# A change to a kernel

A Trainium2 kernel in Tile for eight cores. Each change is traced through the code before it is run; then its result is given, and at the end why.

## The inputs

From the reference program:

~~~python
D_MODEL = 1024
BATCH = 1
SEQ = 128
DEPTH = 2
DEC_BATCH = 1
DEC_SEQ = 1024
PAST_LEN = 128
GRID_W = 64
EPS = 1e-6
N_BRANCH = 3
FN_WIDTH = D_MODEL // 4
FN_GROUPS = 4
POOL_WINDOWS = (2, 4, 8, 16)
POOL_WIDTH = D_MODEL // 4
POOL_GC = POOL_WIDTH // len(POOL_WINDOWS)
N_HEADS = 8
QK_NOPE = D_MODEL // 16
QK_ROPE = D_MODEL // 32
V_DIM = D_MODEL // 16
Q_RANK = D_MODEL // 4
KV_RANK = D_MODEL // 8
ATT_WIDTH = N_HEADS * V_DIM
ROPE_THETA = 10000.0
Q_BLOCK = 128
IN_SIZES = (FN_WIDTH, FN_WIDTH, POOL_WIDTH, POOL_WIDTH, Q_RANK, KV_RANK, QK_ROPE, ATT_WIDTH, N_BRANCH * D_MODEL)
IN_WIDTH = sum(IN_SIZES)
kernel_name = "hybrid_fourier_pool_mla_diffusion_step"
_drawn_inputs = setup_float32
def setup_float32(seed: int = 0) -> dict:
    key = jax.random.key(0)
    ks = jax.random.split(key, 24)
    f32 = jnp.float32
    def nrm(k, shape, s):
        return jax.random.normal(k, shape, f32) * s
    return {
        'x_prompt': nrm(ks[0], (BATCH, SEQ, D_MODEL), 1.0),
        'x_sample': nrm(ks[1], (DEC_BATCH, DEC_SEQ, D_MODEL), 1.0),
        'cache_ckv': nrm(ks[2], (DEC_BATCH, DEPTH, PAST_LEN, KV_RANK), 1.0),
        'cache_krope': nrm(ks[3], (DEC_BATCH, DEPTH, PAST_LEN, QK_ROPE), 1.0),
        'c': nrm(ks[4], (DEC_BATCH, D_MODEL), 1.0),
        'c_ctx': nrm(ks[5], (D_MODEL,), 1.0),
        'norm_g': 1.0 + nrm(ks[6], (DEPTH, D_MODEL), 0.02),
        'w_mod': nrm(ks[7], (DEPTH, D_MODEL, 3 * D_MODEL), 0.5 * D_MODEL ** -0.5),
        'b_mod': nrm(ks[8], (DEPTH, 3 * D_MODEL), 0.01),
        'w_in': nrm(ks[9], (DEPTH, D_MODEL, IN_WIDTH), D_MODEL ** -0.5),
        'pool_w': nrm(ks[10], (DEPTH, len(POOL_WINDOWS), POOL_GC, POOL_GC), POOL_GC ** -0.5),
        'pool_scale': 1.0 + nrm(ks[11], (DEPTH, POOL_WIDTH), 0.02),
        'q_norm_g': 1.0 + nrm(ks[12], (DEPTH, Q_RANK), 0.02),
        'w_q_up': nrm(ks[13], (DEPTH, Q_RANK, N_HEADS * (QK_NOPE + QK_ROPE)), Q_RANK ** -0.5),
        'kv_norm_g': 1.0 + nrm(ks[14], (DEPTH, KV_RANK), 0.02),
        'w_kv_up': nrm(ks[15], (DEPTH, KV_RANK, N_HEADS * (QK_NOPE + V_DIM)), KV_RANK ** -0.5),
        'w_br_a': nrm(ks[16], (DEPTH, FN_WIDTH, D_MODEL), FN_WIDTH ** -0.5),
        'w_br_b': nrm(ks[17], (DEPTH, POOL_WIDTH, D_MODEL), POOL_WIDTH ** -0.5),
        'w_br_c': nrm(ks[18], (DEPTH, ATT_WIDTH, D_MODEL), ATT_WIDTH ** -0.5),
        'w_out': nrm(ks[19], (DEPTH, D_MODEL, D_MODEL), D_MODEL ** -0.5),
        'final_norm_g': 1.0 + nrm(ks[20], (D_MODEL,), 0.02),
    }
def setup_float32(seed=0):
    import zlib
    import numpy as np
    out = dict(_drawn_inputs(seed))
    spreads = {}
    factors = {'cache_ckv': 8.0,
     'cache_krope': 8.0,
     'norm_g': 2.944,
     'b_mod': 3.979,
     'pool_scale': 8.0,
     'q_norm_g': 8.0,
     'w_q_up': 2.746,
     'kv_norm_g': 2.918,
     'final_norm_g': 2.947}
    for name, (base, spread) in spreads.items():
        noise = np.random.default_rng([zlib.crc32(name.encode()), seed]).standard_normal(out[name].shape)
        drawn = base * np.exp(spread * noise) if base else spread * noise
        out[name] = __import__('jax').numpy.asarray(drawn.astype(out[name].dtype))
    for name, factor in factors.items():
        out[name] = (out[name] * factor).astype(out[name].dtype)
    return out
def setup_inputs():
    return {k: jnp.asarray(v).astype(jnp.bfloat16) for k, v in setup_float32(0).items()}
~~~

## The kernel

This version passes the check below.

~~~python
import numpy as np
import concourse.bass as bass
import concourse.tile as tile
from concourse import mybir
BF = mybir.dt.bfloat16
H = mybir.dt.float16
F32 = mybir.dt.float32
ALU = mybir.AluOpType
ACT = mybir.ActivationFunctionType
AX = mybir.AxisListType
ALL = [list(range(8))]
AXES = ("core_a", "core_b", "hbm")
D = 1024
NT = 144
PA, PB, PV, PE_, PC, PK = 0, 256, 512, 1032, 1288, 1416
PW = 1448
def input_shard_spec():
    return {
        "x_sample": (None, AXES, None),
        "x_prompt": (None, AXES, None),
        "w_mod": (None, None, AXES),
        "b_mod": (None, AXES),
    }
def _tables():
    bf = np.float16
    L, P = 1024, 128
    t = np.arange(L)
    W = 2048 + 32 + 512 + 512 + 64
    big = np.zeros((8, 128, W), np.float64)
    rope = np.zeros((8, 32, 2 * NT), np.float64)
    angP = 2 * np.pi * np.outer(np.arange(P), np.arange(P)) / P
    freqs = 10000.0 ** (-np.arange(0, 16, 2) / 16.0)
    def band(n, w):
        left = w // 2
        right = w - 1 - left
        m = np.zeros((n, n))
        for i in range(n):
            lo, hi = max(i - left, 0), min(i + right, n - 1)
            m[lo:hi + 1, i] = 1.0 / (hi - lo + 1)
            m[i, i] -= 1.0
        return m
    bs = [band(L, w) for w in (2, 4, 8, 16)]
    bp = [band(P, w) for w in (2, 4, 8, 16)]
    for r in range(8):
        own = np.arange(128) + r * 128
        ang = 2 * np.pi * np.outer(t, own) / L
        cs = np.concatenate([np.cos(ang), np.sin(ang)], axis=1) / np.sqrt(L)
        big[r, :, :2048] = cs.reshape(8, 128, 256).transpose(1, 0, 2).reshape(128, 2048)
        po = np.arange(16) + r * 16
        big[r, :, 2048:2080] = np.concatenate([np.cos(angP[:, po]), np.sin(angP[:, po])], axis=1) / np.sqrt(P)
        etok = np.concatenate([np.concatenate([np.arange(8), np.arange(120, 128)]) + R * 128 for R in range(8)])
        for w in range(4):
            big[r, :, 2080 + w * 128:2080 + (w + 1) * 128] = bs[w][own][:, own]
            e = bs[w][etok][:, own].copy()
            e[r * 16:(r + 1) * 16] = 0.0
            big[r, :, 2592 + w * 128:2592 + (w + 1) * 128] = e
            big[r, :, 3104 + w * 16:3104 + (w + 1) * 16] = bp[w][:, po]
        row, col = (own // 64).astype(np.float64), (own % 64).astype(np.float64)
        ar, ac = np.outer(freqs, row), np.outer(freqs, col)
        cos = np.concatenate([np.cos(ar), np.cos(ar), np.cos(ac), np.cos(ac)], axis=0)
        sin = np.concatenate([-np.sin(ar), np.sin(ar), -np.sin(ac), np.sin(ac)], axis=0)
        rope[r, :, 0:128] = cos
        rope[r, :, 128:NT] = 1.0
        rope[r, :, NT:NT + 128] = sin
    a64 = 2 * np.pi * np.outer(np.arange(64), np.arange(64)) / 64
    c64 = np.zeros((128, 256))
    for h in range(2):
        s = slice(h * 64, h * 64 + 64)
        c64[s, h * 64:h * 64 + 64] = np.cos(a64) / 8.0
        c64[s, 128 + h * 64:128 + h * 64 + 64] = -np.sin(a64) / 8.0
    ident = np.eye(128)
    const = np.concatenate([c64, ident, np.ones((128, 1))], axis=1)
    return big.astype(bf), rope.astype(bf), const.astype(bf)
def kernel(tc: tile.TileContext, ins: dict, outs: list) -> None:
    nc = tc.nc
    V, S, G, T = nc.vector, nc.scalar, nc.gpsimd, nc.tensor
    big_np, rope_np, const_np = _tables()
    big_d = nc.inline_tensor(big_np, name="tbl_big")
    rope_d = nc.inline_tensor(rope_np, name="tbl_rope")
    const_d = nc.inline_tensor(const_np, name="tbl_const")
    pid = nc.sync.partition_id()
    with tc.tile_pool(name="sb", bufs=1) as sb, tc.psum_pool(name="pp", bufs=1) as pp:
        def ps(shape, dtype=F32, tag="ps", bufs=6):
            return pp.tile(shape, dtype, tag=tag, bufs=bufs, name=tag)
        def mm(out, lhsT, rhs, start=True, stop=True):
            return T.matmul(out, lhsT, rhs, start=start, stop=stop)
        const = sb.tile([128, 385], H, name="const")
        crow = sb.tile([16, 128], BF, name="crow")
        vrow = sb.tile([34, 128], BF, name="vrow")
        xs = sb.tile([128, D], BF, name="xs")
        xp = sb.tile([16, D], BF, name="xp")
        bm = sb.tile([6, 2, 128], BF, name="bm")
        big = sb.tile([128, 3168], H, name="big")
        rope = sb.tile([128, 2 * NT], H, name="rope")
        inflight = []
        def load(out, in_):
            d = nc.sync.dma_start(out=out, in_=in_)
            if len(inflight) >= 3:
                tc.add_manual_dep(d.ins, inflight[-3].ins.name, mybir.DependencyInfo(mybir.DependencyClass.Sync, mybir.DependencyReason.DATA), reason="depth")
            inflight.append(d)
        NB = 10
        def wblk(src, ncols, name):
            t = sb.tile([128, 8, 512], BF, tag="wblk", bufs=NB, name=name)
            v = src.rearrange("(k p) c -> p k c", p=128)
            for k in (0, 4):
                load(t[:, k:k + 4, 0:ncols], v[:, k:k + 4, :])
            return t
        S.dma_start(out=crow[0:8, :], in_=ins["c"][0].rearrange("(k p) -> k p", p=128))
        nc.sync.dma_start(out=crow[8:16, :], in_=ins["c_ctx"][:].rearrange("(k p) -> k p", p=128))
        S.dma_start(out=const[:], in_=const_d[:, :])
        wm0 = wblk(ins["w_mod"][0], 384, "wm0")
        S.dma_start(out=xs[:], in_=ins["x_sample"][0])
        S.dma_start(out=xp[:], in_=ins["x_prompt"][0])
        for l in range(2):
            G.dma_start(out=bm[:, l, :], in_=ins["b_mod"][l].rearrange("(c f) -> c f", c=3).unsqueeze(1).broadcast_to([3, 2, 128]))
        G.dma_start(out=vrow[0:16, :], in_=ins["norm_g"][:, :].rearrange("l (k p) -> (l k) p", p=128))
        G.dma_start(out=vrow[16:24, :], in_=ins["final_norm_g"][:].rearrange("(k p) -> k p", p=128))
        G.dma_start(out=vrow[24:28, :], in_=ins["q_norm_g"][:, :].rearrange("l (k p) -> (l k) p", p=128))
        G.dma_start(out=vrow[28:32, :], in_=ins["pool_scale"][:, :].rearrange("l (k p) -> (l k) p", p=128))
        G.dma_start(out=vrow[32:34, :], in_=ins["kv_norm_g"][:, :])
        nc.sync.dma_start(out=rope[64:96, :], in_=rope_d[bass.ds(pid, 1), :, :].rearrange("o p f -> (o p) f"))
        c64 = const[:, 0:256].rearrange("p (a b) -> p a b", a=2)
        ident = const[:, 256:384]
        onec = const[:, 384:385]
        identb = sb.tile([128, 128], BF, name="identb")
        V.tensor_copy(identb[:], ident)
        identf = sb.tile([128, 128], F32, name="identf")
        V.tensor_copy(identf[:], ident)
        onesf = sb.tile([128, 128], F32, name="onesf")
        V.memset(onesf[:], 1.0)
        mhalf = sb.tile([128, 2], F32, name="mhalf")
        V.memset(mhalf[:], -0.5)
        ctx96 = sb.tile([128, 96], BF, name="ctx96")
        V.memset(ctx96[:], 0.0)
        pwbd = sb.tile([128, 2, 128], BF, name="pwbd")
        V.memset(pwbd[:], 0.0)
        pv = ps([128, 16], BF)
        T.transpose(pv[:], crow[:], identb[0:16, 0:16])
        cT = sb.tile([128, 16], F32, name="cT")
        V.tensor_copy(cT[:], pv[:])
        sct = sb.tile([128, 16], F32, name="sct")
        S.activation(sct[:], pv[:], ACT.Tanh, scale=0.5)
        V.scalar_tensor_tensor(sct[:], sct[:], 1.0, cT[:], ALU.add, ALU.mult)
        scb = sb.tile([128, 8, 2], BF, name="scb")
        V.tensor_scalar(scb[:].rearrange("p k v -> p v k"), sct[:].rearrange("p (v k) -> p v k", v=2), 0.5, None, ALU.mult)
        def mod_start(l, wm):
            pm = ps([128, 3, 2])
            for c in range(3):
                for k in range(8):
                    mm(pm[:, c, :], wm[:, k, c * 128:(c + 1) * 128], scb[:, k, :], k == 0, k == 7)
            mt = sb.tile([128, 6], F32, tag="mt", bufs=1, name="mt")
            V.tensor_copy(mt[:], pm[:].rearrange("p c v -> p (c v)"))
            p6 = ps([6, 128])
            T.transpose(p6[:], mt[:], identf[:])
            msend = sb.tile([6, 128], F32, tag="msend", bufs=1, name="msend")
            V.tensor_tensor(msend[:], p6[:], bm[:, l, :], ALU.add)
            mrecv = sb.tile([48, 128], F32, tag="mrecv", bufs=2, name="mrecv")
            with tc.collective(replica_groups=ALL, shared_outs=[mrecv[:]], sems=1) as cc:
                inc = cc.remote_dma_broadcast_einops(mrecv[:], msend[:], remote_sem=cc.sems[0], repeat="R p f -> S (R p) f")
                cc.wait_inc(cc.sems[0], inc, acquire=[mrecv[:]])
            return mrecv
        def mod_finish(l, mrecv):
            pt = ps([128, 48])
            T.transpose(pt[:], mrecv[:], identf[0:48, 0:48])
            modT = sb.tile([128, 2, 24], F32, tag="modT", bufs=2, name="modT")
            V.tensor_copy(modT[:], pt[:].rearrange("p (j v) -> p v j", v=2))
            A = sb.tile([128, 2, 8], F32, tag="Amod", bufs=2, name="Amod")
            for v in range(2):
                V.scalar_tensor_tensor(A[:, v, :], modT[:, v, 8:16], 1.0, vec[:, 8 * l:8 + 8 * l], ALU.add, ALU.mult)
            gq = sb.tile([128, 2, 8], F32, tag="gq", bufs=2, name="gq")
            G.tensor_scalar(gq[:], modT[:, :, 16:24], 0.25, None, ALU.mult)
            return A, modT, gq
        mr = [mod_start(0, wm0), None]
        win = [ins["w_in"][l] for l in range(2)]
        W = [{}, {}]
        def loads_a(l):
            w = W[l]
            w["C"] = wblk(win[l][:, 1024:1440], 416, "wC")
            w["ckl"] = sb.tile([128, 128], BF, tag="ckl", bufs=2, name="ckl")
            nc.sync.dma_start(out=w["ckl"][:], in_=ins["cache_ckv"][0, l])
            nc.sync.dma_start(out=ctx96[:, 64:96], in_=ins["cache_krope"][0, l])
            w["kv"] = sb.tile([128, 8, 2, 64], BF, tag="wkv", bufs=2, name="wkv")
            load(w["kv"][:], ins["w_kv_up"][l].rearrange("p (h e d) -> p h e d", h=8, e=2))
            w["A"] = wblk(win[l][:, 0:512], 512, "wA")
            w["B"] = wblk(win[l][:, 512:1024], 512, "wB")
            w["q"] = sb.tile([128, 2, 768], BF, tag="wq", bufs=1, name="wq")
            load(w["q"][:], ins["w_q_up"][l].rearrange("(k p) c -> p k c", p=128))
        def loads_b(l):
            w = W[l]
            w["D"] = wblk(win[l][:, 1440:1952], 512, "wD")
            w["G"] = []
            for i in range(6):
                w["G"].append(wblk(win[l][:, 1952 + 512 * i:1952 + 512 * (i + 1)], 512, f"wG{i}"))
                if l == 0 and i == 1:
                    load(big[:], big_d[bass.ds(pid, 1), :, :].rearrange("o p f -> (o p) f"))
                if i == 2:
                    for g in range(4):
                        e = g % 2
                        nc.sync.dma_start(out=pwbd[e * 64:e * 64 + 64, g // 2, e * 64:e * 64 + 64], in_=ins["pool_w"][l, g])
            if l == 0:
                w["mod1"] = wblk(ins["w_mod"][1], 384, "wm1")
            w["br"] = []
            for i in range(2):
                t = sb.tile([128, 8, 512], BF, tag="wblk", bufs=NB, name=f"wbr{i}")
                for nm, k0, k1 in (("w_br_a", 0, 2), ("w_br_b", 2, 4), ("w_br_c", 4, 8)):
                    load(t[:, k0:k1, :], ins[nm][l][:, i * 512:(i + 1) * 512].rearrange("(k p) c -> p k c", p=128))
                w["br"].append(t)
            w["o"] = [wblk(ins["w_out"][l][:, i * 512:(i + 1) * 512], 512, f"wo{i}") for i in range(2)]
        loads_a(0)
        stage = sb.tile([128, 112], H, name="stage")
        G.memset(stage[:], 0.0)
        sndK = sb.tile([128, 8, NT], H, name="sndK")
        G.memset(sndK[96:128], 1.0)
        sndV = sb.tile([128, 776], H, name="sndV")
        G.memset(sndV[:, 0:520], 1.0)
        sndP = sb.tile([16, PW], H, name="sndP")
        G.memset(sndP[:, PV:PV + 520], 1.0)
        kctx = sb.tile([128, 8, 128], H, name="kctx")
        G.memset(kctx[96:128], 1.0)
        vctx = sb.tile([128, 8, 65], H, name="vctx")
        G.memset(vctx[:], 1.0)
        qT = sb.tile([128, 8, NT], H, name="qT")
        hT = sb.tile([128, 8, NT], F32, name="hT")
        sq = sb.tile([128, 8, NT], H, name="sq")
        for half in range(2):
            gs = slice(half * 4, half * 4 + 4)
            pt = ps([128, 4, NT], BF)
            for j in range(4):
                k = half * 4 + j
                T.transpose(pt[:, j, 0:128], xs[:, k * 128:(k + 1) * 128], identb[:])
                T.transpose(pt[:, j, 128:NT], xp[:, k * 128:(k + 1) * 128], identb[0:16, 0:16])
            V.tensor_copy(hT[:, gs, :], pt[:])
            S.activation(sq[:, gs, :], pt[:], ACT.Square)
        pv = ps([128, 34], BF)
        T.transpose(pv[:], vrow[:], identb[0:34, 0:34])
        vec = sb.tile([128, 34], F32, name="vec")
        V.tensor_copy(vec[:], pv[:])
        def pss_mm(pss, sq, ks, nk):
            for j, (lo, hi) in enumerate(((0, 128), (16, 144))):
                for k in ks:
                    mm(pss[:, j:j + 1], sq[:, k, lo:hi], onec, k == 0, k == nk - 1)
        def norm_fin(pss, inv):
            ms = sb.tile([128, 2], F32, tag="ms", bufs=3, name="ms")
            V.tensor_scalar(ms[:], pss[:], inv, 1e-6, ALU.mult, ALU.add)
            rr = sb.tile([128, 2], F32, tag="rr", bufs=3, name="rr")
            G.tensor_tensor(rr[:], ms[:], mhalf[:], ALU.pow)
            dg = sb.tile([128, NT], F32, tag="dg", bufs=2, name="dg")
            V.tensor_scalar(dg[:, 0:128], identf[:], rr[:, 0:1], None, ALU.mult)
            V.tensor_scalar(dg[:, 128:NT], identf[:, 112:128], rr[:, 1:2], None, ALU.mult)
            return dg
        def norm_bc(dg):
            rb = ps([128, NT])
            mm(rb[:], onesf[:], dg[:])
            return rb
        def ctx_kv(l):
            w = W[l]
            pct = ps([128, 2, 128], BF)
            T.transpose(pct[:, 0, :], w["ckl"][:], identb[:])
            T.transpose(pct[0:96, 1, :], ctx96[:], identb[:])
            ckT = sb.tile([128, 128], H, tag="ckT", bufs=1, name="ckT")
            S.copy(ckT[:], pct[:, 0, :])
            S.copy(kctx[64:96], pct[64:96, 1, :].unsqueeze(1).broadcast_to([32, 8, 128]))
            for h0 in (0, 4):
                pkc = ps([128, 4, 128])
                for j in range(4):
                    mm(pkc[:, j, :], w["kv"][:, h0 + j, :, :].rearrange("p e d -> p (e d)"), ckT[:])
                S.copy(kctx[0:64, h0:h0 + 4, :], pkc[0:64])
            pvc = ps([128, 512])
            mm(pvc[:].rearrange("p (h d) -> p h d", h=8), ckT[:], w["kv"][:, :, 1, :])
            S.copy(vctx[:, :, 0:64], pvc[:].rearrange("p (h d) -> p h d", h=8))
        shm = [i + 8 if i % 16 < 8 else i - 8 for i in range(32)]
        pss = ps([128, 2])
        pss_mm(pss, sq, range(8), 8)
        for l in range(2):
            w = W[l]
            loads_b(l)
            wC, wkv, wA, wB, wq, wD, wG, wbr, wo = (w[k] for k in ("C", "kv", "A", "B", "q", "D", "G", "br", "o"))
            dg = norm_fin(pss, 1.0 / D)
            ctx_kv(l)
            rb = norm_bc(dg)
            t1 = sb.tile([128, 8, NT], F32, tag="t1", bufs=1, name="t1")
            for g0 in (0, 4):
                gs = slice(g0, g0 + 4)
                V.tensor_tensor(t1[:, gs, :], hT[:, gs, :], rb[:].unsqueeze(1).broadcast_to([128, 4, NT]), ALU.mult)
            if l == 0:
                mods = mod_finish(0, mr[0])
            A, modT, gq = mods
            xn = sb.tile([128, 8, NT], H, tag="xn", bufs=1, name="xn")
            tp = sb.tile([128, 8, 16], F32, tag="tp", bufs=1, name="tp")
            G.tensor_tensor(tp[:], t1[:, :, 128:NT], A[:, 1, :].unsqueeze(2).broadcast_to([128, 8, 16]), ALU.mult)
            G.tensor_tensor(xn[:, :, 128:NT], tp[:], modT[:, 1, 0:8].unsqueeze(2).broadcast_to([128, 8, 16]), ALU.add)
            for k in range(8):
                if k % 2:
                    S.activation(xn[:, k, 0:128], t1[:, k, 0:128], ACT.Identity, bias=modT[:, 0, k:k + 1], scale=A[:, 0, k:k + 1])
                else:
                    V.tensor_scalar(xn[:, k, 0:128], t1[:, k, 0:128], A[:, 0, k:k + 1], modT[:, 0, k:k + 1], ALU.mult, ALU.add)
            pk = ps([128, 2, NT])
            for k in range(8):
                mm(pk[:, 0, :], wC[:, k, 256:384], xn[:, k, :], k == 0, k == 7)
            sqk = sb.tile([128, 1, NT], H, tag="sqk", bufs=1, name="sqk")
            S.activation(sqk[:, 0, :], pk[:, 0, :], ACT.Square)
            for k in range(8):
                mm(pk[0:96, 1, :], wC[:, k, 320:416], xn[:, k, :], k == 0, k == 7)
            psk = ps([128, 2])
            pss_mm(psk, sqk, range(1), 1)
            dgk = norm_fin(psk, 1.0 / 128)
            krr = sb.tile([128, NT], H, tag="krr", bufs=1, name="krr")
            S.copy(krr[64:96, :], pk[64:96, 1, :])
            kvr = sb.tile([128, NT], F32, tag="kvr", bufs=1, name="kvr")
            S.copy(kvr[:], pk[:, 0, :])
            pab = ps([128, 512])
            for k in range(8):
                mm(pab[:, 0:256], xn[:, k, 0:128], wA[:, k, 0:256], k == 0, k == 7)
            rbk = norm_bc(dgk)
            for k in range(8):
                mm(pab[:, 256:512], xn[:, k, 0:128], wB[:, k, 0:256], k == 0, k == 7)
            ckn = sb.tile([128, NT], H, tag="ckn", bufs=1, name="ckn")
            V.scalar_tensor_tensor(ckn[:], kvr[:], vec[:, 32 + l:33 + l], rbk[:], ALU.mult, ALU.mult)
            krs = sb.tile([128, NT], H, tag="krs", bufs=1, name="krs")
            V.stream_shuffle(krs[64:96, :], krr[64:96, :], shm)
            krc = sb.tile([128, NT], H, tag="krc", bufs=1, name="krc")
            V.tensor_tensor(krc[64:96, :], krr[64:96, :], rope[64:96, 0:NT], ALU.mult)
            V.tensor_tensor(krs[64:96, :], krs[64:96, :], rope[64:96, NT:2 * NT], ALU.mult)
            V.tensor_tensor(krc[64:96, :], krc[64:96, :], krs[64:96, :], ALU.add)
            V.tensor_copy(sndK[64:96, :, :], krc[64:96, :].unsqueeze(1).broadcast_to([32, 8, NT]))
            for h0, n in ((0, 3), (3, 3), (6, 2)):
                pkk = ps([128, 3, NT])
                for j in range(n):
                    mm(pkk[:, j, :], wkv[:, h0 + j, :, :].rearrange("p e d -> p (e d)"), ckn[:])
                if h0 == 3:
                    V.tensor_copy(sndK[0:64, h0:h0 + n, :], pkk[0:64, 0:n, :])
                else:
                    S.copy(sndK[0:64, h0:h0 + n, :], pkk[0:64, 0:n, :])
            pvv = ps([128, 512])
            mm(pvv[:].rearrange("p (h d) -> p h d", h=8), ckn[:, 0:128], wkv[:, :, 1, :])
            V.tensor_copy(sndV[:, 0:520].rearrange("p (h d) -> p h d", h=8)[:, :, 0:64],
                          pvv[:].rearrange("p (h d) -> p h d", h=8))
            S.copy(sndV[:, 520:776], pab[:, 0:256])
            bown = sb.tile([128, 256], H, tag="bown", bufs=1, name="bown")
            S.copy(bown[:], pab[:, 256:512])
            pvp = ps([16, 512])
            mm(pvp[:].rearrange("p (h d) -> p h d", h=8), ckn[:, 128:NT], wkv[:, :, 1, :])
            V.tensor_copy(sndP[:, PV:PV + 520].rearrange("p (h d) -> p h d", h=8)[:, :, 0:64],
                          pvp[:].rearrange("p (h d) -> p h d", h=8))
            pe_ = ps([128, 6, 16])
            for c in range(2):
                for k in range(8):
                    mm(pe_[:, c, :], wA[:, k, c * 128:(c + 1) * 128], xn[:, k, 128:NT], k == 0, k == 7)
                for k in range(8):
                    mm(pe_[:, 2 + c, :], wB[:, k, c * 128:(c + 1) * 128], xn[:, k, 128:NT], k == 0, k == 7)
                edge = xn[:, :, 0:128].rearrange("p k (a b) -> p k a b", b=8)[:, :, 0:16:15, :]
                for k in range(8):
                    mm(pe_[:, 4 + c, :].rearrange("p (a b) -> p a b", b=8), wB[:, k, c * 128:(c + 1) * 128], edge[:, k], k == 0, k == 7)
            eb = sb.tile([128, 6, 16], H, tag="eb", bufs=1, name="eb")
            V.tensor_copy(eb[:], pe_[:])
            pq = ps([128, 2, NT])
            for c in range(2):
                for k in range(8):
                    mm(pq[:, c, :], wC[:, k, c * 128:(c + 1) * 128], xn[:, k, :], k == 0, k == 7)
            sqq = sb.tile([128, 2, NT], H, tag="sqq", bufs=1, name="sqq")
            S.activation(sqq[:], pq[:], ACT.Square)
            qr = sb.tile([128, 2, NT], F32, tag="qr", bufs=1, name="qr")
            S.copy(qr[:], pq[:])
            pet = ps([16, 928], H)
            for c in range(4):
                T.transpose(pet[:, c * 128:(c + 1) * 128], eb[:, c, :], ident)
            for c in range(2):
                T.transpose(pet[:, 512 + c * 128:512 + (c + 1) * 128], eb[:, 4 + c, :], ident)
            T.transpose(pet[:, 768:896], ckn[:, 128:NT], ident)
            T.transpose(pet[:, 896:928], krr[64:96, 128:NT], ident[64:96, 64:96])
            V.tensor_copy(sndP[:, 0:512], pet[:, 0:512])
            V.tensor_copy(sndP[:, PE_:PE_ + 416], pet[:, 512:928])
            rcvK = sb.tile([128, 8, 8, NT], H, tag="rcvK", bufs=1, name="rcvK")
            rcvV = sb.tile([128, 8, 776], H, tag="rcvV", bufs=1, name="rcvV")
            rcvP = sb.tile([128, PW], H, tag="rcvP", bufs=1, name="rcvP")
            with tc.collective(replica_groups=ALL, shared_outs=[rcvK[:], rcvV[:], rcvP[:]], sems=3) as cc:
                rK, rV, rP = cc.sems
                i0 = cc.remote_dma_broadcast_einops(rcvK[:].rearrange("p r h t -> p r (h t)"), sndK[:].rearrange("p h t -> p (h t)"), remote_sem=rK, repeat="R p f -> S p R f")
                i1 = cc.remote_dma_broadcast_einops(rcvV[:], sndV[:], remote_sem=rV, repeat="R p f -> S p R f")
                i2 = cc.remote_dma_broadcast_einops(rcvP[:], sndP[:], remote_sem=rP, repeat="R p f -> S (R p) f")
                cc.wait_inc(rK, i0, acquire=[rcvK[:]])
                cc.wait_inc(rV, i1, acquire=[rcvV[:]])
                cc.wait_inc(rP, i2, acquire=[rcvP[:]])
            psq = ps([128, 2])
            pss_mm(psq, sqq, range(2), 2)
            dgq = norm_fin(psq, 1.0 / 256)
            sz = sb.tile([128, 8, NT], H, tag="sz", bufs=1, name="sz")
            zsrc = [(wA, 256), (wA, 384), (wB, 256), (wB, 384), (wD, 0), (wD, 128), (wD, 256), (wD, 384)]
            def zgroup(c0, n):
                pz = ps([128, 3, NT])
                for j in range(n):
                    wt, o = zsrc[c0 + j]
                    for k in range(8):
                        mm(pz[:, j, :], wt[:, k, o:o + 128], xn[:, k, :], k == 0, k == 7)
                tz = sb.tile([128, 3, NT], H, tag="tz", bufs=2, name="tz")
                S.activation(tz[:, 0:n, :], pz[:, 0:n, :], ACT.Tanh, scale=0.5)
                V.scalar_tensor_tensor(sz[:, c0:c0 + n, :], tz[:, 0:n, :], 1.0, pz[:, 0:n, :], ALU.add, ALU.mult)
            zgroup(0, 3)
            rbq = norm_bc(dgq)
            qn = sb.tile([128, 2, NT], H, tag="qn", bufs=1, name="qn")
            for c in range(2):
                V.scalar_tensor_tensor(qn[:, c, :], qr[:, c, :], vec[:, 24 + 2 * l + c:25 + 2 * l + c], rbq[:], ALU.mult, ALU.mult)
            zgroup(3, 3)
            for h0, n in ((0, 3), (3, 3), (6, 2)):
                pqq = ps([96, 3, NT])
                for j in range(n):
                    h = h0 + j
                    for k in range(2):
                        mm(pqq[:, j, :], wq[:, k, h * 96:(h + 1) * 96], qn[:, k, :], k == 0, k == 1)
                S.activation(qT[0:96, h0:h0 + n, :], pqq[:, 0:n, :], ACT.Copy, scale=96.0 ** -0.5)
            qs = sb.tile([128, 8, NT], H, tag="qs", bufs=1, name="qs")
            qc = sb.tile([128, 8, NT], H, tag="qc", bufs=1, name="qc")
            V.stream_shuffle(qs[64:96], qT[64:96], shm)
            V.tensor_tensor(qc[64:96], qT[64:96], rope[64:96, 0:NT].unsqueeze(1).broadcast_to([32, 8, NT]), ALU.mult)
            V.tensor_tensor(qs[64:96], qs[64:96], rope[64:96, NT:2 * NT].unsqueeze(1).broadcast_to([32, 8, NT]), ALU.mult)
            V.tensor_tensor(qT[64:96], qc[64:96], qs[64:96], ALU.add)
            zgroup(6, 2)
            gt = sb.tile([128, 24, NT], H, tag="gt", bufs=1, name="gt")
            gi = [0]
            def fill(n):
                for i in range(gi[0], min(8, gi[0] + n)):
                    pg = ps([128, 3, NT])
                    for j in range(3):
                        c = i * 3 + j
                        for k in range(8):
                            mm(pg[:, j, :], wG[c // 4][:, k, (c % 4) * 128:(c % 4) * 128 + 128], xn[:, k, :], k == 0, k == 7)
                    S.activation(gt[:, i * 3:i * 3 + 3, :], pg[:], ACT.Tanh, scale=0.5)
                gi[0] = min(8, gi[0] + n)
            fill(2)
            mx = sb.tile([128, 8, 3], F32, tag="mx", bufs=1, name="mx")
            def smax(g):
                p1 = ps([128, 4, 128])
                for j in range(4):
                    mm(p1[:, j, :], qT[0:96, 4 * g + j, 0:128], kctx[0:96, 4 * g + j, :])
                V.tensor_reduce(mx[:, 4 * g:4 * g + 4, 2], p1[:], AX.X, ALU.max)
                for h in range(4 * g, 4 * g + 4):
                    for i in range(2):
                        p1 = ps([128, 512])
                        mm(p1[:].rearrange("p (a b) -> p a b", a=4), qT[0:96, h, 0:128], rcvK[0:96, 4 * i:4 * i + 4, h, 0:128])
                        V.tensor_reduce(mx[:, h, i:i + 1], p1[:], AX.X, ALU.max)
                    if h % 2:
                        fill(1)
                V.tensor_reduce(stage[:, 96 + 4 * g:100 + 4 * g], mx[:, 4 * g:4 * g + 4, :], AX.X, ALU.max, negate=True)
            def maxrow(g):
                p2 = ps([97, 4, 128])
                for j in range(4):
                    h = 4 * g + j
                    mm(p2[:, j, :], stage[:, h:h + 97], ident)
                S.copy(qT[96:97, 4 * g:4 * g + 4, 0:128], p2[96:97])
            kp = sb.tile([128, 8, 128], H, tag="kp", bufs=1, name="kp")
            G.tensor_copy(kp[0:97].rearrange("p h (r t) -> p h r t", t=16),
                          rcvK[0:97, :, :, 128:NT].rearrange("p r h t -> p h r t"))
            cko = sb.tile([128, 160], BF, tag="cko", bufs=1, name="cko")
            G.tensor_copy(cko[:], rcvP[:, PC:PC + 160])
            G.dma_start(out=outs[2][0, l], in_=cko[:, 0:128])
            G.dma_start(out=outs[3][0, l], in_=cko[:, 128:160])
            smax(0)
            smax(1)
            maxrow(0)
            for g in range(2):
                p1 = ps([128, 4, 128])
                for j in range(4):
                    h = 4 * g + j
                    mm(p1[:, j, :], qT[0:96, h, 16:NT], kp[0:96, h, :])
                V.tensor_reduce(stage[:, 104 + 4 * g:108 + 4 * g], p1[:], AX.X, ALU.max, negate=True)
            maxrow(1)
            osb = sb.tile([128, 8, 64], H, tag="osb", bufs=1, name="osb")
            osp = sb.tile([16, 8, 64], H, tag="osp", bufs=1, name="osp")
            def st_ctx(g):
                pc = ps([128, 4, 128])
                for j in range(4):
                    h = 4 * g + j
                    mm(pc[:, j, :], kctx[0:97, h, :], qT[0:97, h, 0:128])
                Pc = sb.tile([128, 4, 128], H, tag="Pc", bufs=2, name="Pc")
                S.activation(Pc[:], pc[:], ACT.Exp)
                return Pc
            def st_head(h):
                Ph = []
                for i in range(2):
                    p1 = ps([128, 4, 128])
                    for r in range(4):
                        mm(p1[:, r, :], rcvK[0:97, 4 * i + r, h, 0:128], qT[0:97, h, 0:128])
                    Pt = sb.tile([128, 4, 128], H, tag="P", bufs=5, name="Pt")
                    S.activation(Pt[:], p1[:], ACT.Exp)
                    Ph.append(Pt)
                return Ph
            def pv_head(po, h, Pc, Ph):
                j = h % 4
                mm(po[:, j, :], Pc[:, j, :], vctx[:, h, :], True, False)
                for r in range(8):
                    mm(po[:, j, :], Ph[r // 4][:, r % 4, :], rcvV[:, r, h * 65:h * 65 + 65], False, r == 7)
            def pv_norm(po, g):
                rc = sb.tile([128, 4], F32, tag="rc", bufs=2, name="rc")
                V.reciprocal(rc[:], po[:, :, 64])
                V.tensor_tensor(osb[:, 4 * g:4 * g + 4, :], po[:, :, 0:64], rc[:].unsqueeze(2).broadcast_to([128, 4, 64]), ALU.mult)
            gg = sb.tile([128, 8, NT], H, tag="qc", bufs=1, name="gg")
            X = sb.tile([128, 2, 2, NT], H, tag="X", bufs=1, name="X")
            pl = sb.tile([128, 2, NT], H, tag="pl", bufs=1, name="pl")
            def fourier1():
                px = ps([128, 2, 256])
                for c in range(2):
                    for r in range(8):
                        mm(px[:, c, :], rcvV[:, r, 520 + c * 128:520 + (c + 1) * 128], big[:, r * 256:(r + 1) * 256], r == 0, r == 7)
                pxp = ps([128, 2, 32])
                for c in range(2):
                    mm(pxp[:, c, :], rcvP[:, PA + c * 128:PA + (c + 1) * 128], big[:, 2048:2080])
                V.tensor_copy(X[:, :, :, 0:128], px[:].rearrange("p c (s t) -> p c s t", s=2))
                V.tensor_copy(X[:, :, :, 128:NT], pxp[:].rearrange("p c (s t) -> p c s t", s=2))
            def fourier2():
                pf = ps([128, 2, NT])
                for c in range(2):
                    mm(pf[:, c, :], c64[:, 0, :], X[:, c, 0, :], True, False)
                    mm(pf[:, c, :], c64[:, 1, :], X[:, c, 1, :], False, True)
                V.tensor_tensor(gg[:, 0:2, :], pf[:], sz[:, 0:2, :], ALU.mult)
            def pool1():
                pw_ = ps([128, 4, 128])
                pwp = ps([128, 4, 16])
                for wi in range(4):
                    c = wi // 2
                    mm(pw_[:, wi, :], bown[:, c * 128:(c + 1) * 128], big[:, 2080 + wi * 128:2080 + (wi + 1) * 128], True, False)
                    mm(pw_[:, wi, :], rcvP[:, PE_ + c * 128:PE_ + (c + 1) * 128], big[:, 2592 + wi * 128:2592 + (wi + 1) * 128], False, True)
                    mm(pwp[:, wi, :], rcvP[:, PB + c * 128:PB + (c + 1) * 128], big[:, 3104 + wi * 16:3104 + (wi + 1) * 16])
                for e in range(2):
                    rs = slice(e * 64, e * 64 + 64)
                    V.tensor_copy(pl[rs, :, 0:128], pw_[rs].rearrange("p (c e) t -> p c e t", e=2)[:, :, e, :])
                    V.tensor_copy(pl[rs, :, 128:NT], pwp[rs].rearrange("p (c e) t -> p c e t", e=2)[:, :, e, :])
            def pool2():
                pm = ps([128, 2, NT])
                for c in range(2):
                    mm(pm[:, c, :], pwbd[:, c, :], pl[:, c, :])
                for c in range(2):
                    V.scalar_tensor_tensor(gg[:, 2 + c, :], pm[:, c, :], vec[:, 28 + 2 * l + c:29 + 2 * l + c], sz[:, 2 + c, :], ALU.mult, ALU.mult)
            Pcs = [st_ctx(0)]
            Ph = st_head(0)
            fourier1()
            pool1()
            p2 = ps([97, 8, 16])
            for h in range(8):
                mm(p2[:, h, :], stage[:, 8 + h:8 + h + 97], ident[:, 112:128])
            S.copy(qT[96:97, :, 128:NT], p2[96:97])
            po = None
            for h in range(8):
                nxt = st_head(h + 1) if h < 7 else None
                if h == 3:
                    Pcs.append(st_ctx(1))
                if h == 0:
                    fourier2()
                    pool2()
                if h == 2 or h == 5:
                    fill(1)
                if h % 4 == 0:
                    po = ps([128, 4, 65], tag="po", bufs=2)
                pv_head(po, h, Pcs[h // 4], Ph)
                if h % 4 == 3:
                    pv_norm(po, h // 4)
                Ph = nxt
            fill(8)
            if l == 0:
                mr[1] = mod_start(1, w["mod1"])
            p1 = ps([128, 8, 16])
            for h in range(8):
                mm(p1[:, h, :], kp[0:97, h, :], qT[0:97, h, 128:NT])
            Pp = sb.tile([128, 8, 16], H, tag="Pp", bufs=1, name="Pp")
            S.activation(Pp[:], p1[:], ACT.Exp)
            y = sb.tile([128, 8, NT], H, tag="qs", bufs=1, name="y")
            GR = ((0, 3), (3, 3), (6, 2))
            def br(b, c0, n, out):
                k0, k1 = ((0, 2), (2, 4), (4, 8))[b]
                pb = ps([128, 3, NT])
                for j in range(n):
                    d = c0 + j
                    for k in range(k0, k1):
                        mm(pb[:, j, :], wbr[d // 4][:, k, (d % 4) * 128:(d % 4) * 128 + 128], gg[:, k, :], k == k0, k == k1 - 1)
                V.scalar_tensor_tensor(out, gt[:, b * 8 + c0:b * 8 + c0 + n, :], 1.0, pb[:, 0:n, :], ALU.add, ALU.mult)
            def brab(c0, n):
                br(0, c0, n, y[:, c0:c0 + n, :])
                yt = sb.tile([128, 3, NT], H, tag="yt", bufs=2, name="yt")
                br(1, c0, n, yt[:, 0:n, :])
                G.tensor_tensor(y[:, c0:c0 + n, :], y[:, c0:c0 + n, :], yt[:, 0:n, :], ALU.add)
            brab(*GR[0])
            for g in range(2):
                po = ps([16, 4, 65])
                for j in range(4):
                    h = 4 * g + j
                    mm(po[:, j, :], Pp[:, h, :], rcvP[:, PV + h * 65:PV + h * 65 + 65])
                rc = sb.tile([128, 4], F32, tag="rc", bufs=2, name="rc")
                V.reciprocal(rc[0:16, :], po[:, :, 64])
                V.tensor_tensor(osp[:, 4 * g:4 * g + 4, :], po[:, :, 0:64], rc[0:16, :].unsqueeze(2).broadcast_to([16, 4, 64]), ALU.mult)
            brab(*GR[1])
            pot = ps([128, 4, NT], H)
            for c in range(4):
                T.transpose(pot[:, c, 0:128], osb[:, 2 * c:2 * c + 2, :].rearrange("p a b -> p (a b)"), ident)
                T.transpose(pot[:, c, 128:NT], osp[:, 2 * c:2 * c + 2, :].rearrange("p a b -> p (a b)"), ident[0:16, 0:16])
            V.tensor_tensor(gg[:, 4:8, :], pot[:], sz[:, 4:8, :], ALU.mult)
            brab(*GR[2])
            for c0, n in GR:
                yt = sb.tile([128, 3, NT], H, tag="yt", bufs=2, name="yt")
                br(2, c0, n, yt[:, 0:n, :])
                V.tensor_tensor(y[:, c0:c0 + n, :], y[:, c0:c0 + n, :], yt[:, 0:n, :], ALU.add)
            if l == 0:
                loads_a(1)
                mods = mod_finish(1, mr[1])
            pss = ps([128, 2], tag="po", bufs=2)
            todo = []
            for c0, n in GR:
                pb = ps([128, 3, NT])
                for j in range(n):
                    d = c0 + j
                    for k in range(8):
                        mm(pb[:, j, :], wo[d // 4][:, k, (d % 4) * 128:(d % 4) * 128 + 128], y[:, k, :], k == 0, k == 7)
                ot = sb.tile([128, 3, 16], F32, tag="ot", bufs=2, name="ot")
                for j in range(n):
                    d = c0 + j
                    V.scalar_tensor_tensor(hT[:, d, 0:128], pb[:, j, 0:128], gq[:, 0, d:d + 1], hT[:, d, 0:128], ALU.mult, ALU.add)
                V.tensor_tensor(ot[:, 0:n, :], pb[:, 0:n, 128:NT], gq[:, 1, c0:c0 + n].unsqueeze(2).broadcast_to([128, n, 16]), ALU.mult)
                V.tensor_tensor(hT[:, c0:c0 + n, 128:NT], hT[:, c0:c0 + n, 128:NT], ot[:, 0:n, :], ALU.add)
                S.activation(sq[:, c0:c0 + n, :], hT[:, c0:c0 + n, :], ACT.Square)
            pss_mm(pss, sq, range(8), 8)
        rb = norm_bc(norm_fin(pss, 1.0 / D))
        yT = sb.tile([128, 8, NT], BF, tag="xn", bufs=1, name="yT")
        fo = sb.tile([128, D], BF, tag="xs", name="fo")
        fp = sb.tile([16, D], BF, tag="xp", name="fp")
        pfo = ps([128, D], BF)
        pfp = ps([16, D], BF)
        for k in range(8):
            V.scalar_tensor_tensor(yT[:, k, :], hT[:, k, :], vec[:, 16 + k:17 + k], rb[:], ALU.mult, ALU.mult)
            T.transpose(pfo[:, k * 128:(k + 1) * 128], yT[:, k, 0:128], identb[:])
            T.transpose(pfp[:, k * 128:(k + 1) * 128], yT[:, k, 128:NT], identb[:])
        S.copy(fo[:], pfo[:])
        V.tensor_copy(fp[:], pfp[:])
        ro = sb.tile([128, 8, D], BF, tag="rcvK", bufs=1, name="ro")
        rp = sb.tile([128, D], BF, tag="rcvP", bufs=1, name="rp")
        with tc.collective(replica_groups=ALL, shared_outs=[ro[:], rp[:]], sems=2) as cc:
            i0 = cc.remote_dma_broadcast_einops(ro[:], fo[:], remote_sem=cc.sems[0], repeat="R p f -> S p R f")
            i1 = cc.remote_dma_broadcast_einops(rp[:], fp[:], remote_sem=cc.sems[1], repeat="R p f -> S (R p) f")
            cc.wait_inc(cc.sems[0], i0, acquire=[ro[:]])
            cc.wait_inc(cc.sems[1], i1, acquire=[rp[:]])
        nc.sync.dma_start(out=outs[1][0].rearrange("(r p) d -> p r d", p=128), in_=ro[:])
        S.dma_start(out=outs[0][0], in_=rp[:])
~~~

## The check

Each version is built for the chip and then run in the instruction-level simulator with its race detector on. The run must end, and the outputs must be finite and agree with the reference within bounds. A version can fail by a data race, a semaphore race, a deadlock, NaN or inf, wrong values, a read of memory that it has not written, or a refusal by the build. The simulator fills memory that was never written with NaN and refuses most reads of bytes that still belong to an earlier tile. Tile gives a tile its slot at its first write; tiles of one tag take their slots in the order in which the code first writes them, while other ready work may be reordered; a deadlock over slots is found when the kernel is built.

## Change 1, to the kernel above

~~~diff
--- before.py
+++ after.py
@@ -2,6 +2,8 @@
 import concourse.bass as bass
 import concourse.tile as tile
 from concourse import mybir
+from concourse.libnrt import PhysicalAddress
+from concourse.replica_groups import get_dma_mask_from_physical, logical_to_physical_core_id
 BF = mybir.dt.bfloat16
 H = mybir.dt.float16
 F32 = mybir.dt.float32
@@ -239,11 +241,14 @@
             for j, (lo, hi) in enumerate(((0, 128), (16, 144))):
                 for k in ks:
                     mm(pss[:, j:j + 1], sq[:, k, lo:hi], onec, k == 0, k == nk - 1)
-        def norm_fin(pss, inv):
+        def norm_rr(pss, inv):
             ms = sb.tile([128, 2], F32, tag="ms", bufs=3, name="ms")
             V.tensor_scalar(ms[:], pss[:], inv, 1e-6, ALU.mult, ALU.add)
             rr = sb.tile([128, 2], F32, tag="rr", bufs=3, name="rr")
             G.tensor_tensor(rr[:], ms[:], mhalf[:], ALU.pow)
+            return rr
+        def norm_fin(pss, inv):
+            rr = norm_rr(pss, inv)
             dg = sb.tile([128, NT], F32, tag="dg", bufs=2, name="dg")
             V.tensor_scalar(dg[:, 0:128], identf[:], rr[:, 0:1], None, ALU.mult)
             V.tensor_scalar(dg[:, 128:NT], identf[:, 112:128], rr[:, 1:2], None, ALU.mult)
@@ -615,25 +620,35 @@
                 V.tensor_tensor(ot[:, 0:n, :], pb[:, 0:n, 128:NT], gq[:, 1, c0:c0 + n].unsqueeze(2).broadcast_to([128, n, 16]), ALU.mult)
                 V.tensor_tensor(hT[:, c0:c0 + n, 128:NT], hT[:, c0:c0 + n, 128:NT], ot[:, 0:n, :], ALU.add)
                 S.activation(sq[:, c0:c0 + n, :], hT[:, c0:c0 + n, :], ACT.Square)
+                if l == 1:
+                    if c0 == 0:
+                        hg = sb.tile([128, 8, NT], H, tag="xn", bufs=1, name="hg")
+                        pfo = ps([128, D], H)
+                        pfp = ps([128, D], H)
+                    G.tensor_tensor(hg[:, c0:c0 + n, :], hT[:, c0:c0 + n, :], vec[:, 16 + c0:16 + c0 + n].unsqueeze(2).broadcast_to([128, n, NT]), ALU.mult)
             pss_mm(pss, sq, range(8), 8)
-        rb = norm_bc(norm_fin(pss, 1.0 / D))
-        yT = sb.tile([128, 8, NT], BF, tag="xn", bufs=1, name="yT")
+        rr = norm_rr(pss, 1.0 / D)
+        for k in range(8):
+            T.transpose(pfo[:, k * 128:(k + 1) * 128], hg[:, k, 0:128], ident)
+            T.transpose(pfp[:, k * 128:(k + 1) * 128], hg[:, k, 16:NT], ident)
         fo = sb.tile([128, D], BF, tag="xs", name="fo")
-        fp = sb.tile([16, D], BF, tag="xp", name="fp")
-        pfo = ps([128, D], BF)
-        pfp = ps([16, D], BF)
-        for k in range(8):
-            V.scalar_tensor_tensor(yT[:, k, :], hT[:, k, :], vec[:, 16 + k:17 + k], rb[:], ALU.mult, ALU.mult)
-            T.transpose(pfo[:, k * 128:(k + 1) * 128], yT[:, k, 0:128], identb[:])
-            T.transpose(pfp[:, k * 128:(k + 1) * 128], yT[:, k, 128:NT], identb[:])
-        S.copy(fo[:], pfo[:])
-        V.tensor_copy(fp[:], pfp[:])
+        fp = sb.tile([128, D], BF, name="fp")
+        S.activation(fo[:, 0:512], pfo[:, 0:512], ACT.Copy, scale=rr[:, 0:1])
+        V.tensor_scalar(fo[:, 512:D], pfo[:, 512:D], rr[:, 0:1], None, ALU.mult)
+        V.tensor_scalar(fp[96:128, :], pfp[96:128, :], rr[96:128, 1:2], None, ALU.mult)
         ro = sb.tile([128, 8, D], BF, tag="rcvK", bufs=1, name="ro")
         rp = sb.tile([128, D], BF, tag="rcvP", bufs=1, name="rp")
-        with tc.collective(replica_groups=ALL, shared_outs=[ro[:], rp[:]], sems=2) as cc:
-            i0 = cc.remote_dma_broadcast_einops(ro[:], fo[:], remote_sem=cc.sems[0], repeat="R p f -> S p R f")
-            i1 = cc.remote_dma_broadcast_einops(rp[:], fp[:], remote_sem=cc.sems[1], repeat="R p f -> S (R p) f")
-            cc.wait_inc(cc.sems[0], i0, acquire=[ro[:]])
-            cc.wait_inc(cc.sems[1], i1, acquire=[rp[:]])
+        with tc.collective(replica_groups=ALL, shared_outs=[ro[:], rp[:]], sems=1) as cc:
+            for arm in tc.SwitchCoreId([mybir.EngineType.Pool], n=256):
+                r = arm.logical % 8
+                def phys(q):
+                    return logical_to_physical_core_id((arm.logical - r + q) % 128, node_id_4=arm.node_id_4)
+                dst = PhysicalAddress.from_phys(phys(0))
+                m = get_dma_mask_from_physical(phys(r), phys(0))
+                for o, i in ((ro[:, r, :], fo[:]), (rp[r * 16:r * 16 + 16, :], fp[112:128, :])):
+                    cc.remote_dma(o, i, remote_sem=cc.sems[0], pid=dst.pnc, routing_id=dst.rid, dma_engine_mask=m)
+                if r == 0:
+                    tot = sum(2 * bin(get_dma_mask_from_physical(phys(q), phys(0))).count("1") for q in range(8))
+                    cc.wait_inc(cc.sems[0], tot, acquire=[ro[:], rp[:]])
         nc.sync.dma_start(out=outs[1][0].rearrange("(r p) d -> p r d", p=128), in_=ro[:])
         S.dma_start(out=outs[0][0], in_=rp[:])
~~~

### Trace

1. Hunks in order.
   - Two imports are added: `PhysicalAddress`, and the core-id and mask helpers.
   - `norm_fin` is split. `norm_rr` keeps `ms`, `rr` and the Pool power; the `dg` part stays in `norm_fin`.
   - In the `l == 1` output loop, `hg` (tag `xn`) is made, `pfo` and `pfp` (tag `ps`, fp16, [128, 1024]) are named, and Pool writes `hg` per group.
   - The tail drops `rb` and `yT`. It transposes `hg` raw and scales by `rr` on evacuation into `fo` (tag `xs`) and a new `fp` of 128 rows.
   - The last collective goes from two broadcasts with waits on every core to two `cc.remote_dma` per core towards `phys(0)`. It uses one semaphore, and the wait sits under `if r == 0`.
   - The two output DMAs are unchanged.

2. Does the split of `norm_fin` change the earlier norms? `rr = norm_rr(pss, inv)` returns the same tile that `dg` then reads, with tag `rr` and 3 slots. Nothing moves for the four earlier kinds of call.

3. Is `hg` written before it is read, and is its slot free?
   - Groups are (0,3), (3,3) and (6,2). The Pool product covers k 0-2, 3-5 and 6-7, so all eight rows exist before the transposes.
   - `vec[:, 16 + c0:16 + c0 + n]` runs 16-18, 19-21 and 22-23, which is `final_norm_g`.
   - The layer-1 `xn` had its last readers in `fill(8)`, ahead of this loop, so the slot can pass on without a cycle.
   - Both inputs and the output of the Pool instruction are in SBUF, which Pool may access.

4. PSUM slots for `pfo` and `pfp`: each takes 1024 × 2 = 2048 bytes, one bank.
   - They are named at c0 = 0 but first written after the three `pb` tiles and the `pss` sums. They therefore take slots fifth and later in code order, not before `pb`.
   - Tag `ps` has 6 banks and `po` has 2, which makes 8. The `pb` tiles release after their vector reads, so no wait cycle forms.

5. Are the transposes legal? `hg` is fp16, `ident` is fp16 and the output is fp16, so the dtype passes uncast. Each output is 128 even, contiguous elements starting at k × 256 bytes. The Trainium skill's PSUM page says 2-byte transposes write whole 4-byte words, and every pair here is an aligned word. Nothing accumulates in these banks.

6. Do the token rows meet the right `rr`?
   - `hg[:, k, 16:NT]` puts token 16 + p on partition p, so the 16 prompt tokens 128-143 land on partitions 112-127.
   - `pss_mm` used (16, 144) for column 1, so `rr[112:128, 1]` belongs to exactly those tokens.
   - The evacuation covers 96-127, a legal quadrant start. Rows 96-111 are finite and unused, and `fp[112:128, :]` is what is sent. For `pfo`, column 0 matches tokens 0-127.

7. ScalarE reads `pfo[:, 0:512]` and VectorE reads `pfo[:, 512:D]`, which is one bank in all quadrants. The Trainium skill's PSUM page makes even two concurrent reads a collision. Tile tracks overlap per bank and orders two engines within a tensor, so the pair runs one after the other. Speed is lost, not order.

8. Range and precision: `hT * vec` goes to fp16 before normalising. The residual is of the order of tens and the gain is about 3, far below 65504. fp16 keeps more mantissa than the final bf16. That suspicion has no number behind it.

9. SBUF: the new `fp` adds 2048 bytes per partition, because `xp` keeps its own slot.
   - Through `rope`, 12802; `wblk` 81920, giving 94722.
   - Constants and modulation tiles 4352, giving 99074; `ckl`, `wkv` and `wq` 7680, giving 106754.
   - `stage` to `sq` 19280, giving 126034; `vec` to `ckT` 1592, giving 127626; `t1` to `krc` 9440, giving 137066.
   - `bown` to `qr` 2432, giving 139498; the receive tiles 33744, giving 173242; `sz` to `gt` 16128, giving 189370.
   - `mx` to `osp` 4512, giving 193882; the rest 11296, giving 205178.
   - With `fp` the sum is 207226, against about 208 KiB. Padding of a few hundred bytes still fits.

10. The collective on core r = 0: `dst` is itself. All eight cores send `ro[:, r, :]` (r 0..7) and `rp[16r:16r+16]`, which tile both destinations completely. Each core makes two DMAs, and `tot` sums 2 × the popcount of each sender's mask. That is right if each masked engine posts one increment; the body of `cc.remote_dma` is not printed. The wait is for the full sum of one semaphore, so two DMAs sharing it cannot satisfy it early. Core 0's output DMAs follow `acquire=[ro[:], rp[:]]`.

11. Middle trip, r = 3: `o` is `ro[:, 3, :]`, but `dst` is `phys(0)`, so the bytes land in core 0's SBUF. No line writes core 3's own `ro` or `rp`, and no core addresses `phys(3)`. The `if r == 0` branch is skipped, so there is no wait and no acquire. Core 7 is the same. Does anything guard the reads?
    - `nc.sync.dma_start(out=outs[1][0]..., in_=ro[:])` and `S.dma_start(out=outs[0][0], in_=rp[:])` stand outside the switch and run on all eight cores.
    - There they read tiles with no writer. The bytes are the old `rcvK` (tag `rcvK`) and `rcvP` contents of layer 1, fp16 keys read as bf16.
    - The removed broadcasts were exactly what filled these tiles on cores 1-7.

12. Could this still be harmless? If only core 0's outputs were compared, values on cores 1-7 would not count. No printed line says which core's output is taken, and the kernel declares only an input shard spec. The check also refuses reads of bytes that belong to an earlier tile, and step 11 is such a read.

13. Deadlock: cores 1-7 wait for nothing and receive no increments, and core 0 receives its full sum. No stale semaphore count arises from the printed lines.

14. Weighing: the arithmetic, banks, slots and space of steps 2-9 close, and core 0's path closes apart from the unseen increment count. The finding is step 11, certain on every schedule for seven cores: the final output DMAs read `ro` and `rp` that nobody wrote there. The forecast is a refused stale read. A pass remains possible should only core 0 be examined and the hand-over of the slot satisfy the simulator.

Verdict before the run: it reads memory that it has not written, or goes out of bounds (chance of passing: 43 in 100).

### Result

The version read memory that it had not written, or went out of bounds.

~~~text
concourse.bass_interp.WorkerFailure: Worker process crashed during simulation: 4 (exit code 1), 6 (exit code 1), 7 (exit code 1), 8 (exit code 1)
Worker 4 raised RuntimeError: Attempt to read data for sbuf tensor rp_2752 (id: 237) accessed memory that's potentially conflicting with
- rcvP_1779 (line 380, id: 178)
(The other workers' errors are in this exception's `raised`, and on stderr.)
~~~

## Trying a fix

Step 11 found it. Worker 4 reads `rp_2752` (id 237) where `rcvP_1779` (line 380, id 178) still owns the bytes. Only `phys(0)` receives data, so only `r == 0` may run the two final output DMAs; gating both, `ro` included, keeps the gather.

~~~diff
--- before.py
+++ after.py
@@ -651,4 +651,6 @@
                     tot = sum(2 * bin(get_dma_mask_from_physical(phys(q), phys(0))).count("1") for q in range(8))
                     cc.wait_inc(cc.sems[0], tot, acquire=[ro[:], rp[:]])
-        nc.sync.dma_start(out=outs[1][0].rearrange("(r p) d -> p r d", p=128), in_=ro[:])
-        S.dma_start(out=outs[0][0], in_=rp[:])
+        for arm in tc.SwitchCoreId([mybir.EngineType.Pool], n=256):
+            if arm.logical % 8 == 0:
+                G.dma_start(out=outs[1][0].rearrange("(r p) d -> p r d", p=128), in_=ro[:])
+                G.dma_start(out=outs[0][0], in_=rp[:])
~~~

Cores 1-7 no longer read either receive tile, while core 0 reads both after the announced total. The second switch branches Pool only, so both DMAs are issued there. The main risk is that cores 1-7 leave `outs[0]` and `outs[1]` unwritten, which fails if every core's outputs are compared. Empty arms and the unprinted increment count of `cc.remote_dma` are smaller risks. The SBUF total is unchanged. Chance of passing: 57 in 100.

The patched version passed the check.

The pass confirms that reading `ro` and `rp` only where `arm.logical % 8 == 0` cures the fault, and that the check accepts `outs[0]` and `outs[1]` unwritten on cores 1 to 7; it was not run on a chip. The gather stays whole. The patch gives up issuing the two output DMAs from `nc.sync` and `S`, since both now go through `G`.

## Why change 1 failed

The check refuses most reads of bytes that still belong to an earlier tile. Before the change the two broadcasts filled `ro` and `rp` on every core, which protected the output DMAs after the collective.

The wait does not replace them. A reader after the join waits for the largest count over the arms, and the join pads the other arms up to it, so on cores 1 to 7 the wait is met without data.

On a chip, not run, cores 1 to 7 would send stale layer-1 bytes to their `outs`. Whether anyone uses those is not printed, although the repaired version passes without writing them.

The trace in hindsight. The forecast was right, and step 11 decided it.

Step 2, "the four earlier kinds of call": `norm_fin` keeps three call sites (`dg`, `dgk`, `dgq`).

Step 3, "last readers in `fill(8)`": `fill(2)`, the four `fill(1)` calls in `smax` and the two at `h == 2` and `h == 5` already make all eight groups, so `fill(8)` emits nothing and the last readers of `xn` are in the `fill(1)` at `h == 5`. That is still ahead of the loop, so the conclusion holds.

Step 4, "slots fifth and later": `pss` has tag `po`, so after the three `pb` tiles `pfo` and `pfp` are the fourth and fifth of tag `ps`.

Step 13, "cores 1-7 wait for nothing", and step 11, "there is no wait and no acquire": their output DMAs wait for the largest arm's count, which the join pads in.

Step 11, "fp16 keys read as bf16": that fits `rcvK` only. The first 1024 columns of `rcvP`, which `rp` covers, held the prompt tokens' fp16 branch inputs and values.

Step 10 left the increment count on an unprinted body. The patched version keeps it and passes in the simulator. That pass also answers step 12: `outs[0]` and `outs[1]` written by core 0 alone suffice for the check. Step 8 guessed the residual's size; the patched version's values agree within the bounds.

To carry over. When a broadcast to all cores becomes a gather to one core, check every later reader of the destination that still runs on all cores: a wait met through the join's padding does not mean that data arrived there.
